# A change to a kernel

A Trainium2 kernel in Tile. Each change is traced through the code before it is run; then its result is given, and at the end why.

## The inputs

From the reference program:

~~~python
D_MODEL = 2048
BATCH = 1
SEQ = 256
DEPTH = 2
N_MIXERS = 2
ATT_GROUPS = ((128, 1), (512, 4), (2048, 16))
N_GROUPS = len(ATT_GROUPS)
HEAD_DIM = 128
HEADS_PER_GROUP = D_MODEL // HEAD_DIM
ATT_WIDTH = HEADS_PER_GROUP * HEAD_DIM
A_IN_COLS = 3 * N_GROUPS * ATT_WIDTH + ATT_WIDTH
BLOCK = 128
N_BUCKETS = 32
MAX_DISTANCE = 2048
CONV_WIDTH = 31
CONV_CH = D_MODEL
B_IN_COLS = 3 * CONV_CH
EPS = 1e-6
N_A = (DEPTH + 1) // 2
N_B = DEPTH // 2
kernel_name = "hybrid_dilated_attn_conformer_conv"
_drawn_inputs = setup_inputs
def setup_inputs(seed: int = 0) -> dict:
    key = jax.random.key(seed)
    ks = jax.random.split(key, 16)
    f32 = jnp.float32
    nrm = lambda k, shape, scale: jax.random.normal(k, shape, f32) * scale
    return {
        "x": nrm(ks[0], (BATCH, SEQ, D_MODEL), 1.0),
        "norm_g": 1.0 + nrm(ks[1], (DEPTH, D_MODEL), 0.02),
        "rel_bias": nrm(ks[2], (N_BUCKETS, N_GROUPS * HEADS_PER_GROUP), 0.3),
        "a_w_in": nrm(ks[3], (N_A, D_MODEL, A_IN_COLS), D_MODEL ** -0.5),
        "a_q_gain": 1.0 + nrm(ks[4], (N_A, N_GROUPS, HEAD_DIM), 0.02),
        "a_k_gain": 1.0 + nrm(ks[5], (N_A, N_GROUPS, HEAD_DIM), 0.02),
        "a_w_out": nrm(ks[6], (N_A, ATT_WIDTH, D_MODEL), ATT_WIDTH ** -0.5),
        "b_w_in": nrm(ks[7], (N_B, D_MODEL, B_IN_COLS), D_MODEL ** -0.5),
        "b_b_in": nrm(ks[8], (N_B, B_IN_COLS), 0.02),
        "b_conv_w": nrm(ks[9], (N_B, CONV_WIDTH, CONV_CH), CONV_WIDTH ** -0.5),
        "b_conv_b": nrm(ks[10], (N_B, CONV_CH), 0.02),
        "b_ln_g": 1.0 + nrm(ks[11], (N_B, CONV_CH), 0.02),
        "b_ln_b": nrm(ks[12], (N_B, CONV_CH), 0.02),
        "b_w_out": nrm(ks[13], (N_B, CONV_CH, D_MODEL), CONV_CH ** -0.5),
        "b_b_out": nrm(ks[14], (N_B, D_MODEL), 0.02),
    }
def setup_inputs(seed=0):
    import zlib
    import numpy as np
    out = dict(_drawn_inputs(seed))
    spreads = {}
    factors = {'norm_g': 4.993,
     'a_q_gain': 8.0,
     'a_k_gain': 8.0,
     'b_b_in': 5.621,
     'b_conv_b': 11.226,
     'b_ln_g': 28.649,
     'b_ln_b': 28.76,
     'b_b_out': 23.864}
    for name, (base, spread) in spreads.items():
        noise = np.random.default_rng([zlib.crc32(name.encode()), seed]).standard_normal(out[name].shape)
        drawn = base * np.exp(spread * noise) if base else spread * noise
        out[name] = __import__('jax').numpy.asarray(drawn.astype(out[name].dtype))
    for name, factor in factors.items():
        out[name] = (out[name] * factor).astype(out[name].dtype)
    return out
~~~

## The kernel

This version passes the check below.

~~~python
import math
from contextlib import ExitStack
import numpy as np
import concourse.bass as bass
import concourse.tile as tile
from concourse import mybir
from concourse.masks import make_identity
from concourse._compat import with_exitstack
F32 = mybir.dt.float32
F32R = mybir.dt.float32r
AF = mybir.ActivationFunctionType
ALU = mybir.AluOpType
AX = mybir.AxisListType
P = 128
D = 2048
S = 256
KT = D // P
NH = 16
NG = 3
DILATION = (1, 4, 16)
WINDOW = (128, 512, 2048)
NSET = 8
CG = 5
TAPS = 31
EPS = 1e-6
NEG = -1.0e30
N_BUCKETS = 32
MAX_DISTANCE = 2048
V_G0, V_G1, V_QG, V_KG, V_BIN = 0, 16, 32, 35, 38
V_CB, V_LG, V_LB, V_BO, V_CW = 86, 102, 118, 134, 150
V_N = V_CW + KT * TAPS
V_HEAD = V_BIN
@with_exitstack
def hybrid_kernel(ctx: ExitStack, tc: tile.TileContext, x_perm, x_nat, vecs, rel, onehot, maskrow,
                  w_in, w_out, v_in, v_out, out):
    nc = tc.nc
    cpool = ctx.enter_context(tc.tile_pool(name="cpool", bufs=1))
    wpool = ctx.enter_context(tc.tile_pool(name="wpool", bufs=5))
    bpool = ctx.enter_context(tc.tile_pool(name="bpool", bufs=1))
    dram = ctx.enter_context(tc.tile_pool(name="dram", bufs=1, space=bass.MemoryType.DRAM))
    psum = ctx.enter_context(tc.tile_pool(name="psum", bufs=1, space=bass.MemoryType.PSUM))
    ctx.enter_context(tc.manual_schedule())
    def bank(tag, name, bufs):
        return psum.tile([P, 512], F32, tag=tag, name=name, bufs=bufs)
    def acc_tile(name):
        return bank("acc", name, 4)
    def t_tile(name):
        return bank("t", name, 2)
    N_A = NSET * CG * 8
    N_WO = N_A + 2 * KT
    N_VI = N_WO + 6 * KT
    N_ALL = N_VI + 2 * KT
    LEAD = 3
    steps = {}
    def at(n, fn, *args):
        steps.setdefault(n, []).append((fn, args))
    units, z_next = [], 0
    for j in range(KT):
        units += [2 * j, 2 * j + 1]
        if j % 2 and z_next < 8:
            units.append(32 + z_next)
            z_next += 1
    units += [32 + j for j in range(z_next, KT)]
    def source(n):
        if n < N_A:
            return w_in[n]
        if n < N_WO:
            return w_out[n - N_A]
        if n < N_VI:
            return v_in[2 * units[(n - N_WO) // 2] + (n - N_WO) % 2]
        return v_out[n - N_VI]
    def low_engine(n):
        if n < N_WO + 6:
            return nc.vector
        if n < N_VI - 3:
            return nc.gpsimd
        return (nc.gpsimd, nc.vector)[n % 2]
    staged = {}
    def stage(n, parts=1):
        raw = wpool.tile([P, 1024], F32, tag="raw", name=f"raw{n}")
        hi = wpool.tile([P, 1024], F32R, tag="hi", name=f"hi{n}")
        lo = wpool.tile([P, 1024], F32R, tag="lo", name=f"lo{n}")
        for p in range(parts):
            sl = slice(p * 1024 // parts, (p + 1) * 1024 // parts)
            nc.sync.dma_start(raw[:, sl], source(n)[:, sl])
            nc.scalar.copy(hi[:, sl], raw[:, sl])
            low_engine(n).tensor_tensor(lo[:, sl], raw[:, sl], hi[:, sl].bitcast(F32), op=ALU.subtract)
        staged[n] = hi, lo
    vec = cpool.tile([P, V_N], F32, name="vec")
    ident = cpool.tile([P, P], F32, name="ident")
    ones = cpool.tile([P, 1], F32, name="ones")
    nhalf = cpool.tile([P, 4], F32, name="nhalf")
    nc.gpsimd.memset(ones, 1.0)
    nc.gpsimd.memset(nhalf, -0.5)
    def rsqrt_mean(dst, src, count, n):
        nc.gpsimd.tensor_scalar(dst, src, 1.0 / count, EPS, op0=ALU.mult, op1=ALU.add)
        nc.gpsimd.tensor_tensor(dst, dst, nhalf[:, :n], op=ALU.pow)
    xh = bpool.tile([P, KT, S], F32R, tag="xh", name="xh")
    xl = bpool.tile([P, KT, S], F32R, tag="xl", name="xl")
    yh = bpool.tile([P, NH, S], F32R, tag="yh", name="yh")
    yl = bpool.tile([P, NH, S], F32R, tag="yl", name="yl")
    ph1 = ExitStack()
    apool = ph1.enter_context(tc.tile_pool(name="apool", bufs=1))
    r0 = cpool.tile([P, 2], F32, name="r0")
    nr0 = cpool.tile([P, 2], F32, name="nr0")
    gqk = cpool.tile([P, NG], F32, name="gqk")
    ssx = apool.tile([P, S], F32, name="ssx")
    def load_x(c):
        xr = apool.tile([P, 2, S], F32, tag=("sc", "pr")[c % 2], name=f"xr{c}", bufs=2)
        nc.sync.dma_start(xr, x_perm[:, c * 2:(c + 1) * 2, :])
        if c == 0:
            nc.sync.dma_start(vec[:, :V_HEAD], vecs[:, :V_HEAD])
        for i in range(2):
            k = c * 2 + i
            g0 = vec[:, V_G0 + k:V_G0 + k + 1]
            nc.scalar.activation(xh[:, k, :], xr[:, i, :], AF.Copy, scale=g0)
            nc.vector.scalar_tensor_tensor(xl[:, k, :], xr[:, i, :], g0, xh[:, k, :].bitcast(F32),
                                           op0=ALU.mult, op1=ALU.subtract)
        sq = apool.tile([P, 2, S], F32, tag="sq", name=f"xsq{c}", bufs=2)
        nc.gpsimd.tensor_tensor(sq, xr, xr, op=ALU.mult)
        if c == 0:
            nc.gpsimd.tensor_tensor(ssx, sq[:, 0], sq[:, 1], op=ALU.add)
        else:
            nc.gpsimd.tensor_tensor(sq[:, 0], sq[:, 0], sq[:, 1], op=ALU.add)
            nc.gpsimd.tensor_tensor(ssx, ssx, sq[:, 0], op=ALU.add)
    def token_sums(ps, c0, src):
        for b in range(2):
            nc.tensor.matmul(ps[:, c0 + b:c0 + b + 1], lhsT=src[:, b * P:(b + 1) * P], rhs=ones, start=True, stop=True)
    def first_norm():
        ps = t_tile("ps_r0")
        token_sums(ps, 0, ssx)
        st = cpool.tile([P, 2], F32, name="st_r0")
        nc.vector.tensor_copy(st, ps[:, :2])
        rsqrt_mean(r0, st, D, 2)
        nc.gpsimd.tensor_scalar(nr0, r0, -1.0, 0.0, op0=ALU.mult, op1=ALU.add)
        nc.vector.scalar_tensor_tensor(gqk, vec[:, V_QG:V_QG + NG], P ** -0.5, vec[:, V_KG:V_KG + NG],
                                       op0=ALU.mult, op1=ALU.mult)
        nc.sync.dma_start(vec[:, V_HEAD:], vecs[:, V_HEAD:])
    btab = dram.tile([NH, 4096], F32, name="btab")
    brow = {}
    def bias_load(f):
        if f == 0:
            brow["rb"] = apool.tile([N_BUCKETS, NG * NH], F32, name="rb")
            nc.sync.dma_start(brow["rb"], rel)
            brow["oh"] = apool.tile([N_BUCKETS, 1024], F32, tag="bt", name="oh", bufs=2)
            brow["row"] = apool.tile([NH, 1024], F32, tag="bt", name="row", bufs=2)
        nc.sync.dma_start(brow["oh"], onehot[:, f * 1024:(f + 1) * 1024])
        nc.sync.dma_start(brow["row"], bass.AP(tensor=maskrow.tensor, offset=maskrow.offset + f * 1024,
                                               ap=[[0, NH], [1, 1024]]))
    def bias_rows(f, half):
        ps = t_tile(f"ps_b{f}_{half}")
        for g, c0, c1 in (((0, 0, 512),), ((1, 0, 256), (2, 256, 512)))[half]:
            nc.tensor.matmul(ps[:NH, c0:c1], lhsT=brow["rb"][:, g * NH:(g + 1) * NH],
                             rhs=brow["oh"][:, half * 512 + c0:half * 512 + c1], start=True, stop=True)
        row = brow["row"][:, half * 512:(half + 1) * 512]
        nc.vector.tensor_tensor(row, ps[:NH, :], row, op=ALU.add)
    def bias_store(f):
        nc.sync.dma_start(btab[:, f * 1024:(f + 1) * 1024], brow["row"])
    for f in range(4):
        at(8 + 6 * f, bias_load, f)
        at(10 + 6 * f, bias_rows, f, 0)
        at(11 + 6 * f, bias_rows, f, 1)
        at(12 + 6 * f, bias_store, f)
    biases = {}
    def load_bias(head):
        bt = apool.tile([P, 2, 512], F32, tag="bt", name=f"bt{head}", bufs=2)
        base = btab[:, :]
        for f in range(4):
            src = bass.AP(tensor=base.tensor, offset=base.offset + head * 4096 + f * 1024,
                          ap=[[1, 64], [128, 8], [1, 64]])
            p0 = (f % 2) * 64
            nc.sync.dma_start(bt[p0:p0 + 64, f // 2, :].rearrange("p (s i) -> p s i", s=8), src)
        biases[head] = bt
    acc_a = {}
    def project(n):
        hi, lo = staged.pop(n)
        cg, kc = divmod(n, 8)
        if kc == 0:
            acc_a[cg] = [acc_tile(f"acc{cg}_{b}") for b in range(2)]
        acc = acc_a[cg]
        for i in range(2):
            k = kc * 2 + i
            wh, wl = hi[:, i * 512:(i + 1) * 512], lo[:, i * 512:(i + 1) * 512]
            for b in range(2):
                sl = slice(b * P, (b + 1) * P)
                nc.tensor.matmul(acc[b], lhsT=xh[:, k, sl], rhs=wh, start=k == 0, stop=False)
                nc.tensor.matmul(acc[b], lhsT=xl[:, k, sl], rhs=wh, start=False, stop=False)
                nc.tensor.matmul(acc[b], lhsT=xh[:, k, sl], rhs=wl, start=False, stop=k == KT - 1)
    class Set:
        pass
    sets = [Set() for _ in range(NSET)]
    for hs in range(NSET):
        sets[hs].qk, sets[hs].qn, sets[hs].rq, sets[hs].pq, sets[hs].pp = {}, {}, {}, {}, {}
        sets[hs].hs = hs
    def qk_sums(hs, g):
        acc = acc_a[hs * CG + g]
        for b in range(2):
            n = f"{hs}_{g}_{b}"
            sq = apool.tile([P, 4, P], F32, tag="sq", name=f"sq{n}", bufs=2)
            nc.scalar.activation(sq, acc[b].rearrange("p (c d) -> p c d", c=4), AF.Square, scale=r0[:, b:b + 1])
            ss = apool.tile([P, 4], F32, tag="ss", name=f"ss{n}", bufs=2)
            nc.vector.tensor_reduce(ss, sq, op=ALU.add, axis=AX.X)
            rq = apool.tile([P, 4], F32, tag="rq", name=f"rq{n}", bufs=2)
            rsqrt_mean(rq, ss, P, 4)
            nc.gpsimd.tensor_scalar(rq, rq, r0[:, b:b + 1], 0.0, op0=ALU.mult, op1=ALU.add)
            sets[hs].rq[g, b] = rq
    def qk_norm(hs, g):
        acc = acc_a.pop(hs * CG + g)
        for b in range(2):
            qn = apool.tile([P, 4, P], F32, tag="qn", name=f"qn{hs}_{g}_{b}", bufs=2)
            nc.vector.tensor_tensor(qn, acc[b].rearrange("p (c d) -> p c d", c=4),
                                    sets[hs].rq[g, b][:, :, None].to_broadcast([P, 4, P]), op=ALU.mult)
            sets[hs].qn[g, b] = qn
    def qk_turn(hs, g, b):
        ps = t_tile(f"psq{hs}_{g}_{b}").rearrange("p (c d) -> p c d", c=4)
        qn = sets[hs].qn.pop((g, b))
        for c in range(4):
            nc.tensor.transpose(ps[:, c, :], qn[:, c, :], ident)
        sets[hs].pq[g, b] = ps
    def qk_split(hs, g, b):
        if b == 0:
            qh = apool.tile([P, 4, S], F32R, tag="qh", name=f"qh{hs}_{g}", bufs=3)
            ql = apool.tile([P, 4, S], F32R, tag="ql", name=f"ql{hs}_{g}", bufs=3)
            sets[hs].qk[g] = qh, ql
        qh, ql = sets[hs].qk[g]
        ps = sets[hs].pq.pop((g, b))
        sl = slice(b * P, (b + 1) * P)
        nc.scalar.copy(qh[:, 0:2, sl], ps[:, 0:2])
        nc.scalar.activation(qh[:, 2:4, sl], ps[:, 2:4], AF.Copy, scale=gqk[:, g:g + 1])
        nc.vector.tensor_tensor(ql[:, 0:2, sl], ps[:, 0:2], qh[:, 0:2, sl].bitcast(F32), op=ALU.subtract)
        nc.vector.scalar_tensor_tensor(ql[:, 2:4, sl], ps[:, 2:4], gqk[:, g:g + 1],
                                       qh[:, 2:4, sl].bitcast(F32), op0=ALU.mult, op1=ALU.subtract)
    def v_split(hs, part, width):
        acc = acc_a[hs * CG + 3 + part]
        out_ = []
        for b in range(2):
            vh = apool.tile([P, width], F32R, tag=f"vh{part}", name=f"vh{hs}_{part}_{b}", bufs=2)
            vl = apool.tile([P, width], F32R, tag=f"vl{part}", name=f"vl{hs}_{part}_{b}", bufs=2)
            nc.scalar.activation(vh, acc[b][:, :width], AF.Copy, scale=r0[:, b:b + 1])
            nc.vector.scalar_tensor_tensor(vl, acc[b][:, :width], r0[:, b:b + 1], vh.bitcast(F32),
                                           op0=ALU.mult, op1=ALU.subtract)
            out_.append((vh, vl))
        if part == 0:
            sets[hs].v01 = out_
        else:
            sets[hs].v2 = out_
    def z_take(hs):
        acc = acc_a.pop(hs * CG + 4)
        sets[hs].zs = []
        for b in range(2):
            zs = apool.tile([P, S], F32, tag="zs", name=f"zs{hs}_{b}", bufs=2)
            nc.scalar.activation(zs, acc[b][:, 256:512], AF.Copy, scale=r0[:, b:b + 1])
            sets[hs].zs.append(zs)
    def z_gate(hs):
        for b in range(2):
            zs = sets[hs].zs[b]
            e = apool.tile([P, S], F32, tag="e", name=f"e{hs}_{b}", bufs=2)
            nc.scalar.activation(e, zs, AF.Exp, scale=-1.0)
            nc.vector.tensor_scalar(e, e, 1.0, None, op0=ALU.add)
            nc.vector.reciprocal(e, e)
            nc.vector.tensor_tensor(zs, zs, e, op=ALU.mult)
    class Unit:
        pass
    def scores(u):
        u.sl = slice(u.b * P, (u.b + 1) * P)
        u.ps = bank("s", f"s{u.n}", 1)
        for g, (c0, c1, ks) in enumerate(((0, 256, slice(0, S)), (256, 384, u.sl), (384, 512, u.sl))):
            qh, ql = u.set.qk[g]
            h = u.h
            nc.tensor.matmul(u.ps[:, c0:c1], lhsT=qh[:, h, u.sl], rhs=qh[:, 2 + h, ks], start=True, stop=False)
            nc.tensor.matmul(u.ps[:, c0:c1], lhsT=qh[:, h, u.sl], rhs=ql[:, 2 + h, ks], start=False, stop=False)
            nc.tensor.matmul(u.ps[:, c0:c1], lhsT=ql[:, h, u.sl], rhs=qh[:, 2 + h, ks], start=False, stop=True)
    def softmax(u):
        sc = apool.tile([P, 512], F32, tag="sc", name=f"sc{u.n}", bufs=2)
        u.m = apool.tile([P, 4], F32, tag="m", name=f"m{u.n}", bufs=4)
        nc.vector.tensor_tensor(sc.rearrange("p (s i) -> p s i", s=8), u.ps.rearrange("p (s i) -> p s i", s=8),
                                biases[u.head][:, u.b, :].rearrange("p (s i) -> p s i", s=8)[:, :, ::-1], op=ALU.add)
        nc.vector.tensor_reduce(u.m[:, 1:2], sc, op=ALU.max, axis=AX.X, negate=True)
        u.pr = apool.tile([P, 4, P], F32, tag="pr", name=f"pr{u.n}", bufs=2)
        nc.scalar.activation(u.pr.rearrange("p a b -> p (a b)"), sc, AF.Exp, bias=u.m[:, 1:2], accum_out=u.m[:, 2:3])
    def weigh(u):
        nc.vector.reciprocal(u.m[:, 3:4], u.m[:, 2:3])
        pr = u.pr.rearrange("p a b -> p (a b)")
        nc.gpsimd.tensor_scalar(pr, pr, u.m[:, 3:4], 0.0, op0=ALU.mult, op1=ALU.add)
    def turn(u):
        u.pt = t_tile(f"pt{u.n}").rearrange("p (c q) -> p c q", c=4)
        for c in range(4):
            nc.tensor.transpose(u.pt[:, c, :], u.pr[:, c, :], ident)
    def split(u):
        if u.b == 0:
            u.set.pp[u.h] = apool.tile([P, 4, 4, P], F32R, tag="pp", name=f"pp{u.n}", bufs=1)
        pp = u.set.pp[u.h]
        hi, lo = pp[:, :, 1 + u.b, :], pp[:, :, 3 * u.b, :]
        nc.scalar.copy(hi, u.pt)
        nc.vector.tensor_tensor(lo, u.pt, hi.bitcast(F32), op=ALU.subtract)
    def values(st, h):
        pp, v01, v2 = st.pp.pop(h), st.v01, st.v2
        st.po = bank("o", f"o{st.hs}_{h}", 1)
        po = st.po
        cs = slice(h * P, (h + 1) * P)
        for i in range(2):
            vh, vl = v01[i]
            for n, (w, m) in enumerate(((vh, pp[:, i, 1:3, :]), (vh, pp[:, i, 0:4:3, :]), (vl, pp[:, i, 1:3, :]))):
                nc.tensor.matmul(po[:, P:3 * P], lhsT=w[:, cs], rhs=m, start=i == 0 and n == 0, stop=False,
                                 skip_group_check=True)
        for b in range(2):
            q0 = (1 + b) * P
            for i, ((vh, vl), col) in enumerate(((v01[b], 2 + h), (v2[b], h))):
                cs = slice(col * P, (col + 1) * P)
                nc.tensor.matmul(po[:, 2 * b * P:2 * (b + 1) * P], lhsT=vh[:, cs], rhs=pp[:, 2 + i, 2 * b:2 * b + 2, :],
                                 start=False, stop=False, skip_group_check=True)
                nc.tensor.matmul(po[:, q0:q0 + P], lhsT=vl[:, cs], rhs=pp[:, 2 + i, 1 + b, :],
                                 start=False, stop=i == 1, skip_group_check=True)
    def gated(st, h):
        po = st.po.rearrange("p (c q) -> p c q", c=4)
        xs = apool.tile([P, 2, P], F32, tag="xs", name=f"xs{st.hs}_{h}", bufs=1)
        st.y = apool.tile([P, 2, P], F32, tag="y", name=f"y{st.hs}_{h}", bufs=2)
        nc.scalar.copy(xs, po[:, 0:4:3, :])
        nc.vector.tensor_tensor(st.y, po[:, 1:3, :], xs, op=ALU.add)
        nc.vector.tensor_tensor(st.y, st.y, st.gz[:, h, :, :], op=ALU.mult)
    def y_split(st, h):
        head = 2 * st.hs + h
        src = st.y.rearrange("p b (f i) -> p (b f) i", f=2)
        hi = yh[:, head, :].rearrange("p (i f) -> p f i", f=4)
        lo = yl[:, head, :].rearrange("p (i f) -> p f i", f=4)
        nc.scalar.copy(hi, src)
        nc.vector.tensor_tensor(lo, src, hi.bitcast(F32), op=ALU.subtract)
    def z_turn(hs):
        sets[hs].pz = t_tile(f"pz{hs}").rearrange("p (h b q) -> p h b q", h=2, b=2)
        for h in range(2):
            for b in range(2):
                nc.tensor.transpose(sets[hs].pz[:, h, b, :], sets[hs].zs[b][:, h * P:(h + 1) * P], ident)
    def z_put(hs):
        sets[hs].gz = apool.tile([P, 2, 2, P], F32, tag="gz", name=f"gz{hs}", bufs=1)
        nc.scalar.copy(sets[hs].gz, sets[hs].pz)
    for hs in range(NSET):
        n0 = hs * CG * 8
        last = hs == NSET - 1
        for h in range(2):
            at(n0 + 34 + 2 * h, load_bias, 2 * hs + h)
        for g in range(NG):
            e = n0 + g * 8 + 7
            if e == 7:
                at(e + 1, first_norm)
                at(e + 2, qk_sums, hs, g)
            else:
                at(e + 1, qk_sums, hs, g)
            at(e + 3, qk_norm, hs, g)
            e += hs > 0 and g == 0
            at(e + 4, qk_turn, hs, g, 0)
            at(e + 5, qk_split, hs, g, 0)
            at(e + 5, qk_turn, hs, g, 1)
            at(e + 6, qk_split, hs, g, 1)
        at(n0 + 32, v_split, hs, 0, 512)
        e = n0 + 39
        at(e + 1 - last, v_split, hs, 1, 256)
        at(e + 1 - last, z_take, hs)
        at(e + 2, z_gate, hs)
        for i in range(4):
            u = Unit()
            u.set, u.h, u.b, u.head, u.n = sets[hs], i // 2, i % 2, 2 * hs + i // 2, f"{hs}_{i}"
            t = e + 1 + 2 * i if last else e + 3 + 3 * i
            for dt, fn in ((0, scores), (1, softmax), (2, weigh), (3, turn), (4, split)):
                at(t + dt, fn, u)
            if u.b == 1:
                at(t + 5, values, sets[hs], u.h)
                at(t + 6, gated, sets[hs], u.h)
                at(t + 7, y_split, sets[hs], u.h)
        at(e + 4 + 2 * last, z_turn, hs)
        at(e + 5 + 2 * last, z_put, hs)
    oacc = {}
    def project_out(n, n0, mh, ml, tag):
        hi, lo = staged.pop(n)
        m = n - n0
        if m < KT:
            if m == 0:
                oacc["w"] = [acc_tile(f"{tag}w{i}") for i in range(4)]
            for ct in range(8):
                acc = oacc["w"][ct // 2][:, (ct % 2) * S:(ct % 2 + 1) * S]
                wh, wl = hi[:, ct * P:(ct + 1) * P], lo[:, ct * P:(ct + 1) * P]
                nc.tensor.matmul(acc, lhsT=wh, rhs=mh[:, m, :], start=m == 0 and ct % 2 == 0, stop=False,
                                 skip_group_check=True)
                nc.tensor.matmul(acc, lhsT=wh, rhs=ml[:, m, :], start=False, stop=False, skip_group_check=True)
                nc.tensor.matmul(acc, lhsT=wl, rhs=mh[:, m, :], start=False, stop=m == KT - 1, skip_group_check=True)
                oacc[ct] = acc
        else:
            ct, half = 8 + (m - KT) // 2, m % 2
            if half == 0:
                oacc[ct] = acc_tile(f"{tag}{ct}")[:, :S]
            products(oacc[ct], hi, lo, half, mh, ml)
    def products(acc, hi, lo, half, mh, ml):
        for i in range(8):
            k = half * 8 + i
            wh, wl = hi[:, i * P:(i + 1) * P], lo[:, i * P:(i + 1) * P]
            nc.tensor.matmul(acc, lhsT=wh, rhs=mh[:, k, :], start=k == 0, stop=False)
            nc.tensor.matmul(acc, lhsT=wh, rhs=ml[:, k, :], start=False, stop=False)
            nc.tensor.matmul(acc, lhsT=wl, rhs=mh[:, k, :], start=False, stop=k == KT - 1)
    f = Set()
    def load_residual():
        f.x1 = bpool.tile([P, KT, S], F32, tag="xh", name="x1")
        for q in range(4):
            nc.sync.dma_start(f.x1[:, q * 4:(q + 1) * 4, :], x_nat[:, q * 4:(q + 1) * 4, :])
    def open_second():
        ph1.close()
        f.pool = ctx.enter_context(tc.tile_pool(name="fpool", bufs=1))
        f.hh = f.pool.tile([P, KT, S], F32R, name="hh")
        f.hl = f.pool.tile([P, KT, S], F32R, name="hl")
        f.gate = f.pool.tile([P, KT, S], F32, name="gate")
        f.d = bpool.tile([P, KT, S], F32, tag="xl", name="d")
        f.ss1 = f.pool.tile([P, S], F32, name="ss1")
        f.r1 = f.pool.tile([P, S], F32, name="r1")
        f.mu = f.pool.tile([P, S], F32, name="mu")
        f.usum = f.pool.tile([P, S], F32, name="usum")
        f.dsum = f.pool.tile([P, S], F32, name="dsum")
        f.qsum = f.pool.tile([P, S], F32, name="qsum")
    def residual(ct):
        nc.vector.tensor_tensor(f.x1[:, ct, :], oacc.pop(ct), f.x1[:, ct, :], op=ALU.add)
    def square_sum(ct):
        if ct == 0:
            nc.scalar.activation(f.ss1, f.x1[:, ct, :], AF.Square)
            return
        sq = f.pool.tile([P, S], F32, tag="sq1", name=f"sq1_{ct}", bufs=2)
        nc.scalar.activation(sq, f.x1[:, ct, :], AF.Square)
        (nc.vector if ct == KT - 1 else nc.gpsimd).tensor_tensor(f.ss1, f.ss1, sq, op=ALU.add)
    def h_split(ct):
        g1 = vec[:, V_G1 + ct:V_G1 + ct + 1]
        nc.scalar.activation(f.hh[:, ct, :], f.x1[:, ct, :], AF.Copy, scale=g1)
        nc.vector.scalar_tensor_tensor(f.hl[:, ct, :], f.x1[:, ct, :], g1, f.hh[:, ct, :].bitcast(F32),
                                       op0=ALU.mult, op1=ALU.subtract)
    at(N_A, load_residual)
    at(N_A + 14, open_second)
    for ct in range(KT):
        if ct < 8:
            at(N_A + KT - 1, residual, ct)
            at(N_A + KT + ct // 2, h_split, ct)
            at(N_A + KT + ct // 2, square_sum, ct)
        else:
            e = N_A + KT + 2 * (ct - 8) + 1
            at(e, residual, ct)
            at(e, h_split, ct)
            at(e, square_sum, ct)
    def spread(ps, c0, col):
        for b in range(2):
            nc.tensor.matmul(ps[:, c0 + b * P:c0 + (b + 1) * P], lhsT=col[:, b:b + 1].to_broadcast([P, P]), rhs=ident,
                             start=True, stop=True)
    def r1_sums():
        f.ps = acc_tile("ps_r1")
        token_sums(f.ps, 0, f.ss1)
        st = f.pool.tile([P, 2], F32, name="st_r1")
        nc.vector.tensor_copy(st, f.ps[:, :2])
        f.rc = f.pool.tile([P, 2], F32, name="rc_r1")
        rsqrt_mean(f.rc, st, D, 2)
    def r1_spread():
        spread(f.ps, S, f.rc)
        nc.scalar.copy(f.r1, f.ps[:, S:2 * S])
    at(N_WO, r1_sums)
    at(N_WO + 1, r1_spread)
    bacc_ = {}
    def project_b(n):
        hi, lo = staged.pop(n)
        i, half = divmod(n - N_WO, 2)
        if half == 0:
            bacc_[units[i]] = acc_tile(f"b{units[i]}")[:, :S]
        products(bacc_[units[i]], hi, lo, half, f.hh, f.hl)
    line = []
    HALF_J = 6
    clock = [0.0]
    def busy(us):
        clock[0] += us
    def run_line(now):
        clock[0] = max(clock[0], now)
        while line and clock[0] < now + 2.64:
            cost, fn, args = line.pop(0)[1:]
            fn(*args)
            busy(cost)
    def glu_gate(j):
        f.tg = f.pool.tile([P, S], F32, tag="tg", name=f"tg{j}", bufs=2)
        nc.vector.tensor_tensor(f.tg, bacc_.pop(2 * j + 1), f.r1, op=ALU.mult)
        bg = V_BIN + 16 + j
        nc.scalar.activation(f.tg, f.tg, AF.Sigmoid, bias=vec[:, bg:bg + 1])
        busy(0.34)
    def glu_value(j):
        f.ta = f.pool.tile([P, S], F32, tag="ta", name=f"ta{j}", bufs=2)
        nc.vector.tensor_tensor(f.ta, bacc_.pop(2 * j), f.r1, op=ALU.mult)
        busy(0.34)
    def glu(j):
        u = f.pool.tile([P, TAPS - 1 + S], F32, tag="u", name=f"u{j}", bufs=3)
        nc.gpsimd.memset(u[:, :TAPS - 1], 0.0)
        nc.vector.scalar_tensor_tensor(u[:, TAPS - 1:], f.ta, vec[:, V_BIN + j:V_BIN + j + 1], f.tg,
                                       op0=ALU.add, op1=ALU.mult)
        busy(0.4)
        at(f.n + 1, conv_line, j, u)
    def conv_line(j, u):
        c = []
        cw = V_CW + j * TAPS
        before = [i for i, x in enumerate(line) if x[0] == ("merge", j - 2)]
        first = (("first", j), 0.0, conv_first, (j, u, cw, c))
        if before:
            line.insert(before[0] + 1, first)
        else:
            conv_first(j, u, cw, c)
        for t in range(2, TAPS):
            line.append((("tap", j), 0.4, conv_tap, (u, cw, c, t)))
        line.append((("merge", j), 0.7, conv_merge, (j, c)))
    def conv_first(j, u, cw, c):
        tags = (("s", "o"), ("t", "t"))[j % 2]
        c += [bank(tags[i], f"c{j}_{i}", 2 if tags[i] == "t" else 1)[:, :S] for i in range(2)]
        nc.scalar.activation(c[0], u[:, 0:S], AF.Identity, scale=vec[:, cw:cw + 1], bias=vec[:, V_CB + j:V_CB + j + 1])
        nc.scalar.activation(c[1], u[:, 1:1 + S], AF.Copy, scale=vec[:, cw + 1:cw + 2])
    def conv_tap(u, cw, c, t):
        nc.vector.scalar_tensor_tensor(c[t % 2], u[:, t:t + S], vec[:, cw + t:cw + t + 1], c[t % 2],
                                       op0=ALU.mult, op1=ALU.add)
    def conv_merge(j, c):
        half = f.pool.tile([P, S], F32, tag="half", name=f"half{j}", bufs=2)
        if j <= HALF_J:
            nc.scalar.copy(half, c[1])
        else:
            nc.vector.tensor_tensor(half, c[1], f.mu, op=ALU.subtract)
        nc.vector.tensor_tensor(f.d[:, j, :], c[0], half, op=ALU.add)
        if j == 0:
            nc.gpsimd.tensor_copy(f.usum, f.d[:, 0, :])
        elif j < HALF_J:
            nc.gpsimd.tensor_tensor(f.usum, f.usum, f.d[:, j, :], op=ALU.add)
            if j == HALF_J - 1:
                at(f.n + 2, mid_sums)
                at(f.n + 4, mid_spread)
        elif j == HALF_J:
            nc.vector.tensor_tensor(f.d[:, :j + 1, :], f.d[:, :j + 1, :], f.mu[:, None, :].to_broadcast([P, j + 1, S]),
                                    op=ALU.subtract)
            busy(2.2)
            at(f.n + 1, gather, 0)
            at(f.n + 2, gather, j)
            for i in range(1, j):
                at(f.n + 2 + 4 * i, gather, i)
        else:
            gather(j)
            if j == KT - 1:
                at(f.n + 2, ln_sums)
    def mid_sums():
        f.ps = acc_tile("ps_mid")
        token_sums(f.ps, 0, f.usum)
        f.mc = f.pool.tile([P, 2], F32, name="mc")
        nc.vector.tensor_scalar(f.mc, f.ps[:, :2], 1.0 / (HALF_J * P), None, op0=ALU.mult)
    def mid_spread():
        spread(f.ps, S, f.mc)
        nc.scalar.copy(f.mu, f.ps[:, S:2 * S])
    def gather(j):
        d = f.d[:, j, :]
        eng = nc.vector if j == KT - 1 else nc.gpsimd
        if j == 0:
            nc.scalar.activation(f.qsum, d, AF.Square)
            return
        sq = f.pool.tile([P, S], F32, tag="sq1", name=f"lsq{j}", bufs=2)
        nc.scalar.activation(sq, d, AF.Square)
        eng.tensor_tensor(f.qsum, f.qsum, sq, op=ALU.add)
        if j == HALF_J:
            nc.gpsimd.tensor_copy(f.dsum, d)
        elif j > HALF_J:
            eng.tensor_tensor(f.dsum, f.dsum, d, op=ALU.add)
    def ln_sums():
        f.ps = acc_tile("ps_ln")
        token_sums(f.ps, 0, f.dsum)
        token_sums(f.ps, 2, f.qsum)
        st = f.pool.tile([P, 4], F32, name="st_ln")
        nc.vector.tensor_scalar(st, f.ps[:, :4], 1.0 / D, None, op0=ALU.mult)
        vv = f.pool.tile([P, 2], F32, name="vv")
        nc.vector.tensor_tensor(vv, st[:, :2], st[:, :2], op=ALU.mult)
        nc.vector.tensor_tensor(vv, st[:, 2:4], vv, op=ALU.subtract)
        f.rn = f.pool.tile([P, 4], F32, name="rn")
        rsqrt_mean(f.rn[:, :2], vv, 1, 2)
        nc.vector.scalar_tensor_tensor(f.rn[:, 2:4], st[:, :2], -1.0, f.rn[:, :2], op0=ALU.mult, op1=ALU.mult)
        at(f.n + 2, ln_spread)
    def ln_spread():
        ps = t_tile("ps_rn")
        spread(ps, 0, f.rn[:, 0:2])
        spread(ps, S, f.rn[:, 2:4])
        f.rnb = f.pool.tile([P, 2, S], F32, name="rnb")
        nc.scalar.copy(f.rnb.rearrange("p a b -> p (a b)"), ps)
        f.bh = bpool.tile([P, KT, S], F32R, tag="yh", name="bh")
        f.bl = bpool.tile([P, KT, S], F32R, tag="yl", name="bl")
        for q in range(KT // 2):
            t = max(f.n + 1 + q, N_VI + 2 * q - 6)
            at(t + 2, norm_low, q)
            at(t + 1, norm_high, q)
            at(t, norm, q)
    def norm(q):
        js = slice(2 * q, 2 * q + 2)
        uq = f.d[:, js, :]
        for i in range(2):
            nc.vector.tensor_tensor(uq, uq, f.rnb[:, i:i + 1, :].to_broadcast([P, 2, S]), op=(ALU.mult, ALU.add)[i])
        for i in range(2):
            j = 2 * q + i
            nc.scalar.activation(f.d[:, j, :], f.d[:, j, :], AF.Silu, scale=vec[:, V_LG + j:V_LG + j + 1],
                                 bias=vec[:, V_LB + j:V_LB + j + 1])
    def norm_high(q):
        js = slice(2 * q, 2 * q + 2)
        uq = f.d[:, js, :]
        nc.vector.tensor_tensor(uq, uq, f.gate[:, js, :], op=ALU.mult)
        nc.scalar.copy(f.bh[:, js, :], uq)
    def norm_low(q):
        js = slice(2 * q, 2 * q + 2)
        uq = f.d[:, js, :]
        nc.vector.tensor_tensor(f.bl[:, js, :], uq, f.bh[:, js, :].bitcast(F32), op=ALU.subtract)
    def z_scale(j):
        nc.vector.tensor_tensor(f.gate[:, j, :], bacc_.pop(32 + j), f.r1, op=ALU.mult)
        busy(0.34)
    def z_silu(j):
        nc.scalar.activation(f.gate[:, j, :], f.gate[:, j, :], AF.Silu, bias=vec[:, V_BIN + 32 + j:V_BIN + 33 + j])
    def add_bias(j):
        nc.scalar.activation(f.x1[:, j, :], f.x1[:, j, :], AF.Identity, bias=vec[:, V_BO + j:V_BO + j + 1])
    glu_end = 0
    for i, un in enumerate(units):
        e = N_WO + 2 * i + 1
        if un >= 32:
            at(e + (i < len(units) - 1), z_scale, un - 32)
        elif un % 2 == 0:
            at(e + 1, glu_value, un // 2)
        else:
            late = 0 if un == 1 else 1
            at(e + late, glu_gate, un // 2)
            at(e + late + 1, glu, un // 2)
            glu_end = e + late + 1
    for i, un in enumerate(units):
        e = N_WO + 2 * i + 1
        if un >= 32:
            j = un - 32
            at(max(e + 2, glu_end + 2 + j // 2), z_silu, j)
    for j in range(KT):
        at(N_WO + 12 + 3 * j, add_bias, j)
    def store(ct):
        o = f.pool.tile([P, S], F32, tag="ob", name=f"ob{ct}", bufs=8)
        nc.vector.tensor_tensor(o, oacc.pop(ct), f.x1[:, ct, :], op=ALU.add)
        if ct == KT - 1:
            nc.sync.dma_start(out[ct], o)
        else:
            at(f.n + 1, nc.sync.dma_start, out[ct], o)
    for ct in range(KT):
        if ct < 8:
            at(N_VI + KT - 1, store, ct)
        else:
            at(N_VI + KT + 2 * (ct - 8) + 1, store, ct)
    load_x(0)
    stage(0, 2)
    make_identity(nc, ident)
    for n in range(1, LEAD):
        load_x(n)
        stage(n)
    for n in range(N_ALL):
        f.n = n
        if n + LEAD < N_ALL:
            if n + LEAD < 8:
                load_x(n + LEAD)
            stage(n + LEAD)
        if n < N_A:
            project(n)
        elif n < N_WO:
            project_out(n, N_A, yh, yl, "wo")
        elif n < N_VI:
            project_b(n)
        else:
            project_out(n, N_VI, f.bh, f.bl, "vo")
        for fn, args in steps.pop(n, ()):
            fn(*args)
        if N_WO <= n:
            run_line(2.64 * (n - N_WO))
def _bucket(dist):
    half = N_BUCKETS // 2
    d = np.maximum(dist, 1).astype(np.float32)
    ratio = np.log(d / np.float32(half)).astype(np.float32) / np.float32(math.log(MAX_DISTANCE / half))
    large = half + (ratio * np.float32(N_BUCKETS - half)).astype(np.int32)
    return np.where(dist < half, dist, np.minimum(large, N_BUCKETS - 1))
def _bias_constants():
    onehot = np.zeros((N_BUCKETS, 4, 8, 128), np.float32)
    mask = np.full((4, 8, 128), NEG, np.float32)
    for f in range(4):
        for s in range(8):
            g = 0 if s < 4 else 1 if s < 6 else 2
            fk = s if s < 4 else 2 * (f // 2) + s % 2
            dil, win = DILATION[g], WINDOW[g]
            for j in range(127):
                dist = 4 * (j - 63) + f - fk
                if dist >= 0 and dist % dil == 0 and dist <= win:
                    mask[f, s, j] = 0.0
                    onehot[int(_bucket(np.array(dist))), f, s, j] = 1.0
    return onehot.reshape(N_BUCKETS, 4096), mask.reshape(1, 4096)
def _tiles(w):
    c = w.shape[1] // P
    return w.reshape(2, 8, P, c, P).transpose(3, 0, 2, 1, 4).reshape(c, 2, P, 1024)
def _out_chunks(w):
    rows = w[:, :1024].reshape(KT, P, 1024)
    return np.concatenate([rows, _tiles(w[:, 1024:]).reshape(KT, P, 1024)])
def kernel(**inputs):
    import concourse.bacc as _bacc
    import concourse.tile as _tile
    from concourse.bass_utils import run_bass_kernel_spmd as _run
    a = {k: np.asarray(v) for k, v in inputs.items()}
    x = a["x"][0]
    arrays = {}
    arrays["x_perm"] = x.reshape(64, 4, KT, P).transpose(3, 2, 1, 0).reshape(P, KT, S)
    arrays["x_nat"] = x.reshape(S, KT, P).transpose(2, 1, 0)
    def cols(v):
        return v.reshape(-1, P).T
    arrays["vecs"] = np.concatenate([
        cols(a["norm_g"][0]), cols(a["norm_g"][1]), a["a_q_gain"][0].T, a["a_k_gain"][0].T,
        cols(a["b_b_in"][0]), cols(a["b_conv_b"][0]), cols(a["b_ln_g"][0]), cols(a["b_ln_b"][0]),
        cols(a["b_b_out"][0]),
        a["b_conv_w"][0].reshape(TAPS, KT, P).transpose(2, 1, 0).reshape(P, KT * TAPS)], axis=1)
    arrays["rel"] = a["rel_bias"]
    arrays["onehot"], arrays["maskrow"] = _bias_constants()
    w = a["a_w_in"][0].reshape(D, 10, NSET, 2 * P)
    order = [0, 1, 3, 4, 6, 7, 2, 5, 8, 9]
    w = np.stack([w[:, o] for o in order], axis=2)
    w = w.reshape(8, 2, P, NSET, CG, 512).transpose(3, 4, 0, 2, 1, 5)
    arrays["w_in"] = w.reshape(NSET * CG * 8, P, 1024)
    arrays["w_out"] = _out_chunks(a["a_w_out"][0])
    vi = a["b_w_in"][0].reshape(D, 3, KT, P)
    ag = vi[:, :2].transpose(0, 2, 1, 3).reshape(D, 2 * D)
    arrays["v_in"] = _tiles(np.concatenate([ag, vi[:, 2].reshape(D, D)], axis=1)).reshape(96, P, 1024)
    arrays["v_out"] = _out_chunks(a["b_w_out"][0])
    arrays = {k: np.ascontiguousarray(v) for k, v in arrays.items()}
    nc = _bacc.Bacc("TRN2", target_bir_lowering=False, num_devices=1)
    args = [nc.dram_tensor(k, v.shape, mybir.dt.from_np(v.dtype), kind="ExternalInput").ap() for k, v in arrays.items()]
    args.append(nc.dram_tensor("out_t", (KT, P, S), F32, kind="ExternalOutput").ap())
    with _tile.TileContext(nc) as tc:
        hybrid_kernel(tc, *args)
    r = _run(nc, [arrays], core_ids=[0])
    got = np.asarray(r.results[0]["out_t"])
    return np.ascontiguousarray(got.reshape(D, S).T)[None]
~~~

## The check

Each version is built for the chip and then run in the instruction-level simulator with its race detector on. The run must end, and the outputs must be finite and agree with the reference within bounds. A version can fail by a data race, a semaphore race, a deadlock, NaN or inf, wrong values, a read of memory that it has not written, or a refusal by the build. The simulator fills memory that was never written with NaN and refuses most reads of bytes that still belong to an earlier tile. Tile gives a tile its slot at its first write; tiles of one tag take their slots in the order in which the code first writes them, while other ready work may be reordered; a deadlock over slots is found when the kernel is built.

## Change 1, to the kernel above

~~~diff
--- before.py
+++ after.py
@@ -74,7 +74,7 @@
             return nc.vector
         if n < N_VI - 3:
             return nc.gpsimd
-        return (nc.gpsimd, nc.vector)[n % 2]
+        return nc.vector if n % 3 == 0 else nc.gpsimd
     staged = {}
     def stage(n, parts=1):
         raw = wpool.tile([P, 1024], F32, tag="raw", name=f"raw{n}")
@@ -399,7 +399,7 @@
     def load_residual():
         f.x1 = bpool.tile([P, KT, S], F32, tag="xh", name="x1")
         for q in range(4):
-            nc.sync.dma_start(f.x1[:, q * 4:(q + 1) * 4, :], x_nat[:, q * 4:(q + 1) * 4, :])
+            at(N_A + 1 + 2 * q, nc.sync.dma_start, f.x1[:, q * 4:(q + 1) * 4, :], x_nat[:, q * 4:(q + 1) * 4, :])
     def open_second():
         ph1.close()
         f.pool = ctx.enter_context(tc.tile_pool(name="fpool", bufs=1))
@@ -579,28 +579,27 @@
         f.bh = bpool.tile([P, KT, S], F32R, tag="yh", name="bh")
         f.bl = bpool.tile([P, KT, S], F32R, tag="yl", name="bl")
         for q in range(KT // 2):
-            t = max(f.n + 1 + q, N_VI + 2 * q - 6)
-            at(t + 2, norm_low, q)
-            at(t + 1, norm_high, q)
-            at(t, norm, q)
+            t = max(f.n + 1 + q, N_VI + 2 * q - 8)
+            for dt, fn in enumerate((norm, norm_silu, norm_gate, norm_high, norm_low)):
+                at(t + dt, fn, q)
     def norm(q):
         js = slice(2 * q, 2 * q + 2)
         uq = f.d[:, js, :]
         for i in range(2):
             nc.vector.tensor_tensor(uq, uq, f.rnb[:, i:i + 1, :].to_broadcast([P, 2, S]), op=(ALU.mult, ALU.add)[i])
-        for i in range(2):
-            j = 2 * q + i
+    def norm_silu(q):
+        for j in (2 * q, 2 * q + 1):
             nc.scalar.activation(f.d[:, j, :], f.d[:, j, :], AF.Silu, scale=vec[:, V_LG + j:V_LG + j + 1],
                                  bias=vec[:, V_LB + j:V_LB + j + 1])
+    def norm_gate(q):
+        js = slice(2 * q, 2 * q + 2)
+        nc.vector.tensor_tensor(f.d[:, js, :], f.d[:, js, :], f.gate[:, js, :], op=ALU.mult)
     def norm_high(q):
         js = slice(2 * q, 2 * q + 2)
-        uq = f.d[:, js, :]
-        nc.vector.tensor_tensor(uq, uq, f.gate[:, js, :], op=ALU.mult)
-        nc.scalar.copy(f.bh[:, js, :], uq)
+        nc.scalar.copy(f.bh[:, js, :], f.d[:, js, :])
     def norm_low(q):
         js = slice(2 * q, 2 * q + 2)
-        uq = f.d[:, js, :]
-        nc.vector.tensor_tensor(f.bl[:, js, :], uq, f.bh[:, js, :].bitcast(F32), op=ALU.subtract)
+        nc.vector.tensor_tensor(f.bl[:, js, :], f.d[:, js, :], f.bh[:, js, :].bitcast(F32), op=ALU.subtract)
     def z_scale(j):
         nc.vector.tensor_tensor(f.gate[:, j, :], bacc_.pop(32 + j), f.r1, op=ALU.mult)
         busy(0.34)
~~~

### Trace

1. Hunks in order.
 - `low_engine`: for n >= N_VI-3, the engine becomes `nc.vector` if n % 3 == 0, else `nc.gpsimd`. It writes `lo` (tag "lo", 5 slots).
 - `load_residual`: the four DMAs into `f.x1` (bpool tag "xh", one slot) move from step N_A to N_A+1, +3, +5, +7.
 - `ln_spread`: the schedule becomes t = max(f.n+1+q, N_VI+2q-8), with five stages at t..t+4 instead of three at t..t+2.
 - `norm` is cut in two (`norm_silu`) and `norm_high` is cut in two (`norm_gate`). `norm_low` has the same operands. Buffers are `f.d`, `f.gate`, `f.bh` (tag "yh") and `f.bl` (tag "yl").

2. `low_engine`. Both engines can run `tensor_tensor` on SBUF operands, and `raw`, `hi`, `lo` are all SBUF tiles. Nothing touches PSUM, which the Trainium skill's PSUM page forbids to GpSimd. `stage` writes the same bytes whichever engine is picked, and Tile places the waits. This closes.

3. `load_residual` runs from the list popped at step N_A. Its `at(N_A + 1 + 2 * q, ...)` adds to steps 321, 323, 325, 327 (N_A = 320), all later than the step being run, so none is lost. Each slice is evaluated with its own q at the call.
 The old holder of "xh" is last read by `project(319)`, before the first DMA. The first reader of `f.x1` is `residual` at N_A+15 = 335, and the last quarter is issued at 327. Closed by `at(N_A + KT - 1, residual, ct)`.

4. Question: are `f.bh` and `f.bl` written before `project_out` reads them? The main loop calls `project_out(n, N_VI, f.bh, f.bl, "vo")` before `for fn, args in steps.pop(n, ())`. For m = 2q the pair must therefore be written by step N_VI+2q-1. With the second term of the max, `norm_low(q)` falls at N_VI+2q-4, which is in time. With the first term it falls at f.n+5+q, so q = 0 needs f.n <= N_VI-6 at `ln_spread`. The old code had `norm_low` at f.n+3+q and needed only f.n <= N_VI-4. The step of `ln_spread` decides.

5. That step follows from `run_line`. Let k = n-N_WO, with N_VI at k = 96 and each step worth 2.64. One channel group costs 29 taps * 0.4 + 0.7 = 12.3 on the line. Outside it, `glu_value` 0.34, `glu_gate` 0.34 and `glu` 0.4 add 1.08, and each `z_scale` adds 0.34.
 From `units`, `conv_line` runs at k = 5, 10, 16, 20, 26, 30, ..., 76, 80. Odd j fall at 10, 20, ..., 80; even j from 2 on at 16, 26, ..., 76.

6. First trips.
 - j=0: the clock starts at 13.2. Work 12.3 plus 0.34 (k=6), 0.34 (k=8) and 0.4 (k=9) gives 26.58. The merge starts at 25.88 < 26.4, so it runs at k=9.
 - j=1 at k=10: `z_scale` brings 26.92. Adding 12.3 and 1.08 gives 40.3, below 42.24, so the clock idles up to 42.24 at k=16.
 - j=2 and j=3: 42.24 + 24.6 + 2.16 = 69.0, and the value at k=26 makes 69.34, above now = 68.64. From here the line stays busy.

7. Middle and last trips. Ten steps are 26.4 long and bring 24.6 + 2.16 + 0.34 = 27.1 of work, so the lag grows. At k=76, with all work through j=13 counted, the clock is 69.34 + 5*27.1 + 2.2 = 207.04; the 2.2 is from the j == HALF_J merge.
 Then j=14 and j=15 add 24.6, and k=78, 79, 80 add 0.34 + 0.4 + 0.34, giving 232.72. The later `z_scale` calls at k = 82, 84, 86 add 1.02, so the merge of j=15 would start at 233.04.
 The limit at k=87 is 88*2.64 = 232.32, so it does not run there. At k=88 one more `z_scale` moves the start to 233.38, below 234.96, so it runs. An f.n of N_VI-6 would need the merge at k=86, whose limit is 229.68, more than 3 us short.

8. `conv_merge(15)` at k=88 places `ln_sums` by `at(f.n + 2, ln_sums)` at k=90. That places `ln_spread` at k=92, which is N_VI-4. The old schedule then has `norm_low(0)` at N_VI-1, exactly the last allowed step, which agrees with the passing version.

9. New schedule, by hand, with f.n = N_VI-4.
 - q=0: t = max(N_VI-3, N_VI-8) = N_VI-3. `norm` -3, `norm_silu` -2, `norm_gate` -1, `norm_high` at N_VI, `norm_low` at N_VI+1. `project_out(N_VI)` reads `mh[:, 0, :]` and `ml[:, 0, :]` before either is written. At N_VI+1, `mh[:, 1, :]` is present but `ml[:, 1, :]` is not, since `norm_low(0)` follows the projection in that step.
 - q=1: t = N_VI-2, high at N_VI+1, low at N_VI+2. `project_out(N_VI+2)` reads `ml[:, 2, :]` before the write.
 - q=2: t = N_VI-1, low at N_VI+3, needed at N_VI+4: in time.
 - q=7: t = max(N_VI+4, N_VI+6), low at N_VI+10, needed at N_VI+14: in time.
 The gain of two steps in `- 8` cannot help q=0, because the other term of the max governs.

10. What does the early read see? `f.bh` and `f.bl` are new tiles on tags "yh" and "yl", and their first writes are `norm_high(0)` and `norm_low(0)`. At step N_VI neither has been written, so neither has a slot. The bytes behind the tags are those of the attention output tiles `yh` and `yl`. Dependencies follow code order, so a later write cannot feed an earlier matmul. This is a read of an unwritten tile, not a race and not a wait cycle.

11. Remaining places. The five stages of one q run in strictly increasing steps; `norm_silu`, `norm_gate` and `norm_high` each read what the one before wrote in `f.d`, and `norm_low` reads `f.d` and `f.bh`. `norm_gate(0)` at N_VI-1 (k=95) reads `f.gate` 0 and 1, whose `z_silu` ran at k=81. `norm_gate(7)` at N_VI+8 follows the last `z_silu` at k=97. Operands are all SBUF, with the dtypes used before. No fault here.

12. Weighing. Hunks 1 and 2 hold. The split chain is two steps longer while `ln_spread` comes only four steps before N_VI, so the first output projection is emitted ahead of the first writes of `f.bh` and `f.bl`. This is fixed by the Python emission order and holds on every schedule. The forecast is a read of memory never written, met at the first matmul of step N_VI. It may be reported already when the build meets a tile that has no slot, but the fault is the same.

Verdict before the run: it reads memory that it has not written, or goes out of bounds (chance of passing: 4 in 100).

### Result

The version read memory that it had not written, or went out of bounds.

~~~text
RuntimeError: Attempt to read data for sbuf tensor bh_13364 (id: 1998) accessed memory that's potentially conflicting with
  - yh_79 (line 100, id: 12)
~~~

## Trying a fix

Trace steps 9 and 10 found this. `bh_13364` (id 1998) is the unwritten `f.bh`, and `yh_79` (line 100, id 12) is the earlier holder of tag "yh". The repair must cap each stage at N_VI+2q-1, which covers `f.bl` for q = 0 and 1 too.

~~~diff
--- before.py
+++ after.py
@@ -582,5 +582,5 @@
             t = max(f.n + 1 + q, N_VI + 2 * q - 8)
             for dt, fn in enumerate((norm, norm_silu, norm_gate, norm_high, norm_low)):
-                at(t + dt, fn, q)
+                at(min(t + dt, N_VI + 2 * q - 1), fn, q)
     def norm(q):
         js = slice(2 * q, 2 * q + 2)
~~~

With `ln_spread` at N_VI-4, q = 0 runs at -3, -2, -1, -1, -1 and q = 1 at -2, -1, 0, +1, +1, relative to N_VI. Stages sharing a step are registered in chain order, and every stage still falls after `ln_spread`. From q = 2 on, the cap changes nothing. No tile or slot is added, and `f.gate` is ready. A second fault, hidden in the moved DMAs or the engine choice, is the small remaining risk. Chance of passing: 94 in 100.

The patched version passed the check.

The run confirms that the capped stages end in time; the patched version was not run on a chip. The patch cures the fault, but gives up separate steps for the last three stages of q=0 and the last two of q=1. "The repair must cap each stage" is too strong: with the delays of `at(f.n + 2, ln_sums)` and `at(f.n + 2, ln_spread)` cut to `f.n + 1`, `ln_spread` would fall at N_VI-6 and `norm_low(0)` at N_VI-1 (not run).

## Why change 1 failed

In each step the loop emits `project_out` before the popped steps, so a stage has to be placed at least one step before its reader. The rule comes from the code's emission order and the message. Before the change, the three stages of q=0 ended at N_VI-1, one step before `project_out(N_VI)`; the five-stage chain puts `norm_high(0)` at N_VI and `norm_low(0)` at N_VI+1. A program in the failing order would feed the chip's matmuls attention output, so harm (not run).

The trace in hindsight. The forecast was right. Step 9 decided it, resting on the k=92 for `ln_spread` found in steps 5 to 8; recounted, these hold. The result settles step 10 on whose bytes lie behind the tag. It leaves open step 9's late low-part reads for q=0 and q=1, which follow from the same printed schedule. In the patched version `norm_low(0)` falls at N_VI-1 and `norm_low(1)` at N_VI+1, before their reads.

To carry over. When a chain of scheduled stages before a consumer is lengthened, compute the real step at which the chain starts, here through the `line` clock, and check both terms of the `max` for the first trips. Count whether the consumer is emitted before or after the stages of its own step.
